# A change to a kernel

A Trainium2 kernel in raw Bass. Each change is traced through the code before it is run; then its result is given, and at the end why.

## The inputs

From the reference program:

~~~python
D_MODEL = 2048
BATCH = 1
SEQ = 256
DEPTH = 1
HEAD_DIM = 128
GRID_W = 64
Q_BLOCK = 128
A_Q_HEADS = 8
A_KV_HEADS = 2
A_GROUP = A_Q_HEADS // A_KV_HEADS
B_HEADS = 8
WIN_ROWS_MAX = 8
WIN_COLS = 16
A_WIDTH = A_Q_HEADS * HEAD_DIM
B_WIDTH = B_HEADS * HEAD_DIM
MIX_WIDTH = A_WIDTH + B_WIDTH
A_KV_WIDTH = A_KV_HEADS * HEAD_DIM
IN_WIDTH = A_WIDTH + 2 * A_KV_WIDTH + 3 * B_WIDTH
D_FF = 4 * D_MODEL
PLE_DIM = 256
ROPE_THETA = 10000.0
ROPE_AXIS_DIM = HEAD_DIM // 2
NORM_EPS = 1e-6
CTX_LEN = 256
D_CONV = D_MODEL // 2
CONV_WIDTH = 31
CONV_PAD = (CONV_WIDTH - 1) // 2
D_HGRN = D_MODEL // 2
HGRN_HEAD_DIM = 128
HGRN_HEADS = D_HGRN // HGRN_HEAD_DIM
HGRN_CHUNK = 64
D_FF_2 = 4 * D_MODEL
N_MOD = 6
EPS = 1e-6
D_IN = 5 * D_HGRN + 2 * D_CONV + 2 * D_MODEL
_drawn_inputs = setup_inputs
def setup_inputs(seed=0):
    out = dict(first_inputs(seed))
    for name, value in second_inputs(seed + 1).items():
        if name != "x":
            out[name + "_2"] = value
    return out
def setup_inputs(seed=0):
    import zlib
    import numpy as np
    out = dict(_drawn_inputs(seed))
    spreads = {}
    factors = {'q_norm': 3.73,
     'k_norm': 3.203,
     'pre_ple_norm': 5.635,
     'ctx_2': 8.0,
     'c_ctx_2': 8.0,
     'b_mod_2': 3.637,
     'norm_pre_mix_2': 5.952,
     'norm_post_mix_2': 7.9,
     'norm_pre_mlp_2': 6.643,
     'norm_post_mlp_2': 7.849,
     'conv_dw_b_2': 64.0,
     'conv_ln_g_2': 64.0,
     'conv_ln_b_2': 200.0,
     'hgrn_lb_logits_2': 8.0,
     'hgrn_norm_g_2': 8.0}
    for name, (base, spread) in spreads.items():
        noise = np.random.default_rng([zlib.crc32(name.encode()), seed]).standard_normal(out[name].shape)
        drawn = base * np.exp(spread * noise) if base else spread * noise
        out[name] = __import__('jax').numpy.asarray(drawn.astype(out[name].dtype))
    for name, factor in factors.items():
        out[name] = (out[name] * factor).astype(out[name].dtype)
    return out
~~~

## The kernel

This version passes the check below. Parts that the changes do not touch are left out, as marked.

~~~python
from contextlib import ExitStack
import numpy as np
import concourse.bass as bass
from concourse import mybir
ALU = mybir.AluOpType
ACT = mybir.ActivationFunctionType
F32 = mybir.dt.float32
F32R = mybir.dt.float32r
I8 = mybir.dt.int8
AX_X = mybir.AxisListType.X
P = 128
T = 256
TH = T // P
D = 2048
KT = D // P
NCH = 512
HD = 128
GRID = 64
ROWS = T // GRID
A_Q, A_KV, B_H = 8, 2, 8
IN1 = (A_Q + 2 * A_KV + 3 * B_H) * HD
DFF = 4 * D
PLE = 256
RPB_R, RPB_C = 15, 31
WIN = 16
EPS = 1e-6
SCALE = float(HD) ** -0.5
DH = 1024
HH = DH // HD
TAPS = 31
NSLOT = 4
# ... lines 32 to 38 stand in the diff
    [("conv_dw_w_2b", 120)],
    [("conv_dw_b_2", 8), ("conv_ln_g_2", 8), ("conv_ln_b_2", 8)],
]
COL = {}
_n = 0
for _g in VEC_GROUPS:
    for _name, _rows in _g:
        COL[_name] = _n
        _n += _rows
NCOL = _n
# ... lines 49 to 55 left out
RMS = {k: n for n, k in enumerate(["norm0", "post0", "norm1", "post1", "norm2", "post2", "normc", "norm3", "post3", "norm4",
                                   "post4"])}
def shape_constants():
# ... lines 59 to 72 left out
    ident = np.eye(P, dtype=np.float32)
# ... lines 74 to 76 left out
    split = []
    for m in LEVELS:
        first = np.array([b + i for b in range(0, P, 2 * m) for i in range(m)])
# ... lines 80 to 90 left out
        for th in range(TH):
# ... lines 92 to 99 left out
    early = np.concatenate([rope, colmask], 1)
    return {"k_small": small, "k_early": np.ascontiguousarray(early),
            "k_sums": np.ascontiguousarray(sums), "k_masks": np.ascontiguousarray(masks)}
def build(nc, I, out):
    ctx = ExitStack()
    with ctx:
# ... lines 106 to 108 left out
        def at(name, shape, dt, offset):
            size = int(np.prod(shape[1:])) * (1 if dt == I8 else 4)
            assert offset + size <= limit, (name, offset + size, limit)
            return nc.alloc_sbuf_tensor_at(name, shape, dt, offset=offset)
# ... lines 113 to 117 left out
        def sem(name):
            return ctx.enter_context(nc.semaphore(name))
        K = 1024
# ... lines 121 to 126 left out
        xhi = sb("xhi", [P, KT, T], F32R)
        xlo_at = cursor[0]
        xlo = sb("xlo", [P, KT, T], F32R)
# ... lines 130 to 134 left out
        res = sb("res", [P, TH, D], F32)
        small = sb("small", [P, 2 * P], F32)
        ident = small[:, 0:P]
        ones = small[:, P:2 * P]
        cols = sb("cols", [P, NCOL], F32)
# ... lines 140 to 147 left out
        stat = sb("stat", [P, 160], F32)
        ngain_at = cursor[0]
        ngain = sb("ngain", [P, NCH], F32)
        work_at = cursor[0]
        early = at("early", [P, 2 * TH * HD + GRID], F32, lev_at)
        rope = early[:, 0:2 * TH * HD].rearrange("p (s h d) -> p s h d", s=2, h=TH)
        colmask = early[:, 2 * TH * HD:]
        xs = at("xs", [P, TH, D], F32, work_at + 16 * K)
        yrow = at("yrow", [P, TH, D], F32, work_at)
        gbc = at("gbc", [P, D], F32, work_at + 32 * K)
        rrow = at("rrow", [P, TH, NCH], F32, work_at + 32 * K)
        sqrow = at("sqrow", [P, TH, NCH], F32, work_at + 36 * K)
        grow = at("grow", [P, TH, D], F32, work_at + 16 * K)
# ... lines 161 to 167 stand in the diff
        NA = A_Q + A_KV
        SET = NA // 2
        proj = at("proj", [P, TH, IN1], F32, work_at)
        bm = at("bm", [P, TH, B_H, T], F32, work_at + 36 * K)
        NB = B_H * RPB_R * RPB_C
        bias_rows = nc.dram_tensor("bias_rows", (GRID, NB), F32, kind="Internal").ap()
        qkT = at("qkT", [P, 26, T], F32, hhi_at)
        prob = at("prob", [P, 2, TH, T], F32, hhi_at + 26 * K)
        probT = [at("probT0", [P, TH, T], F32, hhi_at + 30 * K), at("probT1", [P, TH, T], F32, work_at + 52 * K)]
        gqk = at("gqk", [P, NA * HD], F32, hhi_at)
        rota = at("rota", [P, 2, SET * HD], F32, hhi_at + 8 * K)
# ... lines 179 to 228 left out
        ps = ctx.enter_context(nc.psum_tensor("ps", [P, 8, NCH], F32))
        TB = [4, 5]
        MB = 6
        landed = [sem(f"landed{i}") for i in range(NSLOT)]
        hi_done = sem("hi_done")
        lo_done = sem("lo_done")
        pe_done = sem("pe_done")
        acc_free = sem("acc_free")
        t_done = sem("t_done")
        t_free = sem("t_free")
        t_hi = sem("t_hi")
        x_lo = sem("x_lo")
# ... lines 241 to 247 stand in the diff
        c_exp = sem("c_exp")
        mod_out = sem("mod_out")
        half_set = sem("half_set")
        silu_done = sem("silu_done")
        m_landed = [sem(f"m_landed{i}") for i in range(MSLOT)]
        m_mul = sem("m_mul")
        m_red = sem("m_red")
        bias_copied = sem("bias_copied")
        bias_in = sem("bias_in")
        bias_done = sem("bias_done")
        gqk_in = sem("gqk_in")
# ... lines 259 to 275 left out
        ss_done = sem("ss_done")
        ms_done = sem("ms_done")
        rstd_done = sem("rstd_done")
# ... lines 279 to 341 left out
        S = {}
        for k in NORMS:
            S["xs", k] = sem(f"xs_{k}")
# ... lines 345 to 349 left out
        w_in, w_o, w_up, w_down = (pieces(I[n][0]) for n in ("w_in", "w_o", "w_up", "w_down"))
# ... lines 351 to 359 left out
        plan = {}
# ... lines 361 to 394 left out
        TURN_U = 4
# ... lines 396 to 399 left out
        def bank(g):
            return 2 * (g % 2)
        EBANK = (4, 0)
        def slots(table, first, n=8):
            return {s - first: f for s, f in table.items() if first <= s < first + n}
        def col(name, n=KT):
            return cols[:, COL[name]:COL[name] + n]
        def rows_of(x):
            return x.rearrange("(h p) n -> p h n", p=P)
        TG = {}
        tc = [0, 0]
        for name, groups, counted in (("norm0", 8, 1), ("attention", 13, 0), ("norm1", 8, 1), ("mlp1", 8 * NSB, 1),
                                      ("norm2", 8, 1), ("ple", 1, 1), ("normc", 8, 1), ("norm3", 8, 1), ("u", 4, 0),
                                      ("o2", 4, 1), ("y", 8, 1), ("norm4", 8, 1),
                                      ("mlp2", 8 * NSB, 1)):
            TG[name] = tuple(tc)
            tc = [tc[0] + groups, tc[1] + groups * counted]
        block = ctx.enter_context(nc.Block())
# ... lines 418 to 437 stand in the diff
                sp.dma_start(raw[:, s % NSLOT], src).then_inc(landed[s % NSLOT], 16)
            def chunk(w, p, col, n=8, s=0, extra=()):
                for u in range(n):
                    load(w[:, u, :, bass.ds(col, NCH)], p + u, s + u)
                    if u in extra:
                        extra[u]()
            def bias_load(n):
                r, h = n // B_H, n % B_H
                src = bass.AP(bias_rows.tensor, h * RPB_R * RPB_C + (7 - r) * RPB_C + 15,
                              [[NB - 1, GRID], [RPB_C, ROWS], [1, GRID]])
                dst = bm[GRID * (r % 2):GRID * (r % 2) + GRID, r // 2, h].rearrange("p (a b) -> p a b", a=ROWS)
                sp.dma_start(dst, src).then_inc(bias_in, 16)
            def two_biases(n):
                if n == 0:
# ... lines 452 to 461 stand in the diff
            def mod_load(i, k, q):
                sp.wait_ge(m_mul, mod_ops(i, k, q - MSLOT))
                sp.dma_start(mraw[:, q % MSLOT], w_mod[:, q % 8, :, bass.ds(mod_chunk_of(i, k, q // 8) * NCH, NCH)])\
                    .then_inc(m_landed[q % MSLOT], 16)
            def mlp(k, up, down):
                p0 = plan[k][0]
                with sp.Fori(0, NSB) as i:
                    for j, (kind, c) in enumerate(SEQ):
                        p = i * (8 * len(SEQ)) + (p0 + 8 * j)
                        extra = mod_extra(k, j, lambda q: mod_load(i, k, q))
                        if kind == "U":
                            chunk(up, p, i * D + c * NCH, extra=extra)
                        else:
                            for u in range(8):
                                src = down[:, bass.ds(i * 8 + u, 1), :, c * NCH:(c + 1) * NCH]
# ... lines 477 to 500 left out
        def _(act):
            def split(p, s):
                if isinstance(p, int) and p >= n_pieces:
                    return
                act.wait_ge(landed[s % NSLOT], (p - s % NSLOT) * 4 + 16)
                if not (isinstance(p, int) and p < NSLOT):
                    act.wait_ge(pe_done, p - (NSLOT - 1))
                nc.scalar.activation(whi[:, s % NSLOT], raw[:, s % NSLOT], ACT.Copy).then_inc(hi_done, 1)
            def chunk(p, evac=None, n=8, s=0, extra=(), held=0):
                for u in range(n):
                    if u in extra:
                        extra[u]()
                    if u < n - held:
                        split(p + (3 + u), s + 3 + u)
                if evac:
                    act.wait_ge(pe_done, p + n)
                    evac()
            def evac_to(dst, col, g, func=ACT.Copy, scale=1.0):
                def f():
                    for th in range(TH):
                        ins = nc.scalar.activation(dst[:, th, bass.ds(col, NCH)], ps[:, bank(g) + th], func, scale=scale)
                    ins.then_inc(acc_free, 1)
                return f
            def norm(k, src, wait_src, gain):
                wait_src(act)
                nc.scalar.activation(xs[:, 0], src[:, 0], ACT.Square, accum_out=stat[:, 0:1]).then_inc(ss_done, 1)
                act.wait_ge(rstd_done, RMS[k] + 1)
                nc.scalar.activation(xs[:, 0], src[:, 0], ACT.Copy, scale=stat[:, 8:9]).then_inc(S["xs", k], 1)
                t0, h0 = TG[k]
                for g in range(KT // 2):
                    act.wait_ge(t_done, t0 + g + 1)
                    for j in range(2):
                        ins = nc.scalar.activation(xhi[:, 2 * g + j], ps[:, TB[(t0 + g) % 2], j * T:(j + 1) * T], ACT.Copy,
                                                   scale=gain[:, 2 * g + j:2 * g + j + 1])
                    ins.then_inc(t_hi, 1)
            def postnorm(k, row, wait_row, gain):
# ... lines 537 to 558 stand in the diff
            def turn_out(g):
                act.wait_ge(t_done, t0 + g + 1)
                nc.scalar.activation(qkT[:, 2 * g:2 * g + 2], ps[:, TB[(t0 + g) % 2]].rearrange("p (a b) -> p a b", a=2), ACT.Copy)\
                    .then_inc(t_free, 1)
            def softmax_exp(i):
                act.wait_ge(mx_done, i + 1)
                for th in range(TH):
                    if i < B_H:
                        src, sc = prob[:, i % 2, th], 1.0
                    else:
                        src, sc = ps[:, i % 2, th * T:(th + 1) * T], SCALE
# ... lines 570 to 572 left out
                    ins = nc.scalar.activation(prob[:, i % 2, th], src, ACT.Exp, bias=stat[:, 32 + k:33 + k], scale=sc,
                                               accum_out=stat[:, 36 + k:37 + k])
# ... lines 575 to 581 left out
            def out_hi(i):
                act.wait_ge(o_done, i + 1)
                nc.scalar.activation(xhi[:, HEAD_KT[i]], ps[:, 6 + i % 2, 0:T], ACT.Copy).then_inc(o_hi, 1)
# ... lines 585 to 600 left out
            postnorm("post0", yrow, lambda e: e.wait_ge(acc_free, plan["mlp1"][1] + 2), I["post_mix_norm"][0])
            norm("norm1", res, lambda e: e.wait_ge(S["res", "post0"], 2), col("pre_mlp_norm"))
            def mlp(i, k, u0):
                p0, g0 = plan[k]
                seq, t0 = SEQ, TG[k][0]
                for j, (kind, c) in enumerate(seq):
                    def turned(c=seq[j - 1][1]):
                        for h in range(2):
                            act.wait_ge(t_done, i * 8 + (t0 + 2 * c + h + 1))
                            nc.scalar.activation(hhi[:, 4 * c + 2 * h:4 * c + 2 * h + 2],
                                                 ps[:, TB[(t0 + h) % 2]].rearrange("p (a b) -> p a b", a=2), ACT.Copy)\
                                .then_inc(t_hi, 1)
                    def relu(c=c, j=j):
# ... lines 614 to 616 left out
                        ins.then_inc(acc_free, 1)
                    chunk(i * (8 * len(seq)) + (p0 + 8 * j), relu if kind == "U" else None,
                          extra={TURN_U: turned} if j and seq[j - 1][0] == "U" else {})
            with act.Fori(0, NSB) as i:
                mlp(i, "mlp1", 0)
            postnorm("post1", yrow, lambda e: e.wait_ge(acc_free, plan["gate"][1] + 2), I["post_mlp_norm"][0])
            act.wait_ge(m_mul, mod_ops(0, "mlp2", -1))
            act.dma_start(prow[:], rows_of(I["p"][0, 0])).then_inc(p_in, 16)
# ... lines 625 to 640 left out
            def norm_mod(k, src, wait_src):
# ... lines 642 to 645 left out
                t0, h0 = TG[k]
# ... lines 647 to 654 left out
            for c in range(6):
                chunk(p0 + 8 * c, evac_to(pctx[:, c // 2], c % 2 * NCH, g0 + c, *((ACT.Copy, 1.0) if c < 2 else (ACT.Exp, -1.0))),
                      extra={5: lb_exps} if c == 0 else {})
# ... lines 658 to 674 left out
                def f():
                    for th in range(TH):
                        ins = nc.scalar.activation(dst[:, th, col:col + NCH], ps[:, bank(g) + th], ACT.Sigmoid)
                    ins.then_inc(sig_done, 1)
                return f
            def half_evac(dst, c, g, func=ACT.Copy):
                def f():
                    for th in range(TH):
                        ins = nc.scalar.activation(dst[:, c % 2, th], ps[:, bank(g) + th], func)
                    ins.then_inc(acc_free, 1)
# ... lines 685 to 802 left out
            def out_squares(pair):
# ... lines 804 to 806 left out
                for j in range(4):
                    c = (2 * pair + j % 2) * HD
                    ins = nc.scalar.activation(rows5[:, RQ, j // 2, c:c + HD], ps[:, 6, j * HD:(j + 1) * HD], ACT.Square,
                                               accum_out=stat[:, 40 + j:41 + j])
                ins.then_inc(on_sq, 1)
            def out_scaled(pair):
                act.wait_ge(on_rstd, pair + 1)
                for j in range(4):
                    c = (2 * pair + j % 2) * HD
                    ins = nc.scalar.activation(rows5[:, RQ, j // 2, c:c + HD], ps[:, 6, j * HD:(j + 1) * HD], ACT.Copy,
                                               scale=stat[:, 44 + j:45 + j])
# ... lines 818 to 856 left out
            def y_high(g):
# ... lines 858 to 861 left out
                nc.scalar.activation(xhi[:, 2 * g:2 * g + 2], ps[:, TB[(t0 + g) % 2]].rearrange("p (a b) -> p a b", a=2), ACT.Copy)\
                    .then_inc(t_hi, 1)
            def reload_rows():
                act.wait_ge(pe_done, plan["ho"][0])
                act.dma_start(res[:], scratch).then_inc(reload, 16)
# ... lines 867 to 876 left out
            def postnorm_gated(k, n, row, wait_row):
                wait_row(act)
                nc.scalar.activation(xs[:, 0], row[:, 0], ACT.Square, accum_out=stat[:, 0:1]).then_inc(ss_done, 1)
                act.wait_ge(gb_done, n + 1)
                nc.scalar.activation(gbc[:], ps[:, 0:4].rearrange("p a b -> p (a b)"), ACT.Copy).then_inc(S["gain", k], 16)
            act.wait_ge(reload, 16)
            postnorm_gated("post3", 0, yrow, lambda e: e.wait_ge(acc_free, plan["mlp2"][1] + 2))
            norm_mod("norm4", res, lambda e: e.wait_ge(S["res", "post3"], 2))
            with act.Fori(0, NSB) as i:
                mlp(i, "mlp2", 16)
            postnorm_gated("post4", 1, yrow, lambda e: e.wait_ge(acc_free, plan["end"][1] + 2))
            for th in range(TH):
                act.wait_ge(S["res", "post4"], 2)
                act.dma_start(rows_of(out[0])[:, th], res[:, th]).then_inc(out_done, 16)
            act.wait_ge(out_done, 32)
        @block.tensor
        def _(pe):
            def turn(t, parts):
                if t >= 2:
                    pe.wait_ge(t_free, t - 1)
                for c, src in parts:
                    ins = nc.tensor.transpose(ps[:, TB[t % 2], c:c + P], src, ident)
                ins.then_inc(t_done, 1)
            def norm_turn(k, g):
                turn(TG[k][0] + g, [(j * T + th * P, xs[:, th, (2 * g + j) * P:(2 * g + j + 1) * P])
                                    for j in range(2) for th in range(TH)])
            def norm(k):
                pe.wait_ge(S["xs", k], 2)
                for g in range(KT // 2):
                    norm_turn(k, g)
            def chunk(p, g, hi, lo, n=8, s=0, par=None, inserts=None):
                par = g if par is None else par
                pe.wait_ge(acc_free, g + 1)
                for u in range(n):
                    if inserts and u in inserts:
                        inserts[u]()
                    pe.wait_ge(lo_done, p + (u + 1))
                    for th in range(TH):
                        for k in range(2):
                            kt = 2 * u + k
                            for m, (a, b) in enumerate(((hi, whi), (hi, wlo), (lo, whi))):
                                ins = nc.tensor.matmul(ps[:, bank(par) + th], a[:, kt, th * P:(th + 1) * P],
                                                       b[:, (s + u) % NSLOT, k], start=(kt == 0 and m == 0),
                                                       stop=(kt == 2 * n - 1 and m == 2))
                    ins.then_inc(pe_done, 1)
            def first_chunk(p, g, turn_group, groups, ready, base):
                after = 2
                def before(u):
                    for n in range(after + 2 * u, groups if u == 2 else after + 2 * u + 2):
                        if u <= 2:
                            turn_group(n)
                    pe.wait_ge(ready, base + u + 1)
# ... lines 929 to 945 stand in the diff
            pe.wait_ge(acc_free, plan["o"][1] + 2)
            o_q, o_k = (A_Q + 2 * A_KV) * HD, (A_Q + 2 * A_KV + B_H) * HD
            o_v = o_k + B_H * HD
            t0 = TG["attention"][0]
            def turn_heads(g, a, b):
                turn(t0 + g, [(j * T + th * P, proj[:, th, c:c + HD]) for j, c in enumerate((a, b)) for th in range(TH)])
            def scores(i):
                if i >= 2:
                    pe.wait_ge(sc_free if i - 2 < B_H else exp_done, i - 1)
                q, k = (2 * i, 2 * i + 1) if i < B_H else (16 + i - B_H, 16 + A_Q + (i - B_H) // (A_Q // A_KV))
# ... lines 956 to 979 left out
            pe.wait_ge(t_free, t0 + 8)
            scores(0)
            for i in range(NHEAD + 2):
                if i + 1 == B_H:
# ... lines 984 to 986 left out
                    pe.wait_ge(t_free, t0 + 13)
# ... lines 988 to 999 left out
            pe.wait_ge(t_free, TG["mlp1"][0])
            def mlp(i, k, u0):
                p0, g0 = plan[k]
                seq, t0 = SEQ, TG[k][0]
                for j, (kind, c) in enumerate(seq):
                    def turn_hidden(c=seq[j - 1][1]):
                        pe.wait_ge(sq_done, i * 8 + (2 * (u0 + c) + 4))
                        for h in range(2):
                            pe.wait_ge(t_free, i * 8 + (t0 + 2 * c + h - 1))
# ... lines 1009 to 1025 left out
                    inserts = {3: turn_hidden} if prev == "U" else {}
# ... lines 1027 to 1251 left out
            def wo_part(u):
                for g in {2: (6,), 3: (7,)}.get(u, ()):
                    y_turn(g)
                pe.wait_ge(t_free, TG["y"][0] + u + 1)
# ... lines 1256 to 1258 left out
            def gate_rows(k, g_end):
                pe.wait_ge(mcol_done, k + 1)
                pe.wait_ge(acc_free, g_end + 2)
                for kt in range(KT):
                    ins = nc.tensor.matmul(ps[:, kt // 4, kt % 4 * P:(kt % 4 + 1) * P], mcol[:, k, kt:kt + 1].to_broadcast([P, P]),
                                           ident, start=True, stop=True)
# ... lines 1265 to 1272 left out
        def _(dve):
            steps = [0]
            def step(ins):
                steps[0] += 1
                ins.then_inc(dve_step, 1)
                dve.wait_ge(dve_step, steps[0])
            def split(p, s):
                if isinstance(p, int) and p >= n_pieces:
                    return
                dve.wait_ge(hi_done, p + 1)
                nc.vector.tensor_tensor(wlo[:, s % NSLOT], raw[:, s % NSLOT], whi[:, s % NSLOT].bitcast(F32), ALU.subtract)\
                    .then_inc(lo_done, 1)
            def chunk(p, evac=None, n=8, s=0, extra=(), held=0):
                for u in range(n):
                    if u in extra:
                        extra[u]()
                    if u < n - held:
                        split(p + (3 + u), s + 3 + u)
                if evac:
                    dve.wait_ge(pe_done, p + n)
                    evac()
            def mean_square(k, src, wait_src):
                wait_src(dve)
                nc.vector.tensor_tensor_reduce(out=xs[:, 1], in0=src[:, 1], in1=src[:, 1], scale=1.0, scalar=0.0,
                                               op0=ALU.mult, op1=ALU.add, accum_out=stat[:, 1:2]).then_inc(ss_done, 1)
                dve.wait_ge(ss_done, 2 * RMS[k] + 2)
                nc.vector.tensor_scalar(stat[:, 4:6], stat[:, 0:2], 1.0 / D, EPS, ALU.mult, ALU.add).then_inc(ms_done, 1)
            def norm(k, src, wait_src, gain):
                mean_square(k, src, wait_src)
                dve.wait_ge(rstd_done, RMS[k] + 1)
                nc.vector.tensor_scalar(xs[:, 1], src[:, 1], stat[:, 9:10], None, ALU.mult).then_inc(S["xs", k], 1)
                t0, h0 = TG[k]
                for g in range(KT // 2):
                    dve.wait_ge(t_hi, h0 + g + 1)
                    for j in range(2):
                        kt = 2 * g + j
                        ins = nc.vector.scalar_tensor_tensor(out=xlo[:, kt], in0=ps[:, TB[(t0 + g) % 2], j * T:(j + 1) * T],
                                                             scalar=gain[:, kt:kt + 1], in1=xhi[:, kt].bitcast(F32),
                                                             op0=ALU.mult, op1=ALU.subtract)
                    ins.then_inc(t_free, 1)
            def postnorm(k, row, wait_row):
                mean_square(k, row, wait_row)
                dve.wait_ge(rstd_done, RMS[k] + 1)
                dve.wait_ge(S["gain", k], 16)
                for th in range(TH):
                    nc.vector.scalar_tensor_tensor(out=xs[:, th], in0=row[:, th], scalar=stat[:, 8 + th:9 + th], in1=gbc[:],
# ... lines 1319 to 1329 stand in the diff
                ra, rb = rota[:, 0], rota[:, 1]
                h3 = pj.rearrange("p (h d) -> p h d", d=HD)
                h4 = pj.rearrange("p (h b s c) -> p h b s c", b=2, s=2, c=HD // 4)
                r4 = rb.rearrange("p (h b s c) -> p h b s c", b=2, s=2, c=HD // 4)
                s4 = rope[:, 1, th].rearrange("p (b s c) -> p b s c", b=2, s=2)
                def squares():
                    if n == 0:
                        dve.wait_ge(acc_free, plan["in"][1] + 5)
                        dve.wait_ge(gqk_in, 32)
                        dve.wait_ge(early_in, 16)
                    step(nc.vector.tensor_tensor(ra, pj, pj, ALU.mult))
                def mean_squares():
                    step(nc.vector.tensor_reduce(stat[:, 16:16 + SET], ra.rearrange("p (h d) -> p h d", d=HD), AX_X, ALU.add))
                    nc.vector.tensor_scalar(stat[:, 16:16 + SET], stat[:, 16:16 + SET], 1.0 / HD, EPS, ALU.mult, ALU.add)\
                        .then_inc(qk_ss, 1)
                def norm_heads():
                    dve.wait_ge(qk_rstd, n + 1)
                    step(nc.vector.tensor_tensor(h3, h3, stat[:, 24:24 + SET].unsqueeze(2).to_broadcast([P, SET, HD]), ALU.mult))
                def gain():
                    step(nc.vector.tensor_tensor(pj, pj, gqk[:, w:w + SET * HD], ALU.mult))
                def by_cos():
                    nc.vector.tensor_tensor(ra.rearrange("p (h d) -> p h d", d=HD), h3,
                                            rope[:, 0, th].unsqueeze(1).to_broadcast([P, SET, HD]), ALU.mult)
                def by_sin(s):
                    ins = nc.vector.tensor_tensor(r4[:, :, :, s], h4[:, :, :, 1 - s],
                                                  s4[:, :, s].unsqueeze(1).to_broadcast([P, SET, 2, HD // 4]), ALU.mult)
                    if s == 1:
                        step(ins)
                def total():
                    nc.vector.tensor_tensor(pj, ra, rb, ALU.add).then_inc(rope_done, 1)
                    dve.wait_ge(rope_done, n + 1)
# ... lines 1361 to 1367 stand in the diff
                if i < B_H:
                    if i >= 2:
                        dve.wait_ge(pt_done, i - 1)
                    ins = nc.vector.scalar_tensor_tensor(out=prob[:, i % 2], in0=ps[:, i % 2].rearrange("p (a b) -> p a b", a=TH),
                                                         scalar=SCALE, in1=bm[:, :, i], op0=ALU.mult, op1=ALU.add)
                    ins.then_inc(sc_free, 1)
                    dve.wait_ge(sc_free, i + 1)
                    step(nc.vector.tensor_reduce(stat[:, k:k + 2], prob[:, i % 2], AX_X, ALU.max))
                    s = -1.0
                else:
                    step(nc.vector.tensor_reduce(stat[:, k:k + 2], ps[:, i % 2].rearrange("p (a b) -> p a b", a=TH), AX_X, ALU.max))
                    s = -SCALE
                nc.vector.tensor_scalar(stat[:, k:k + 2], stat[:, k:k + 2], s, None, ALU.mult).then_inc(mx_done, 1)
# ... lines 1381 to 1387 left out
            def out_lo(i):
                dve.wait_ge(o_hi, i + 1)
                nc.vector.tensor_tensor(xlo[:, HEAD_KT[i]], ps[:, 6 + i % 2, 0:T], xhi[:, HEAD_KT[i]].bitcast(F32), ALU.subtract)\
# ... lines 1391 to 1395 left out
                if 1 <= i <= NHEAD:
                    normalise(i - 1)
                if i >= 3:
                    out_lo(i - 3)
            p0, g0 = plan["o"]
# ... lines 1401 to 1411 stand in the diff
            dve.wait_ge(macc_clear, 1)
            def mod_product(i, k, q):
                dve.wait_ge(m_landed[q % MSLOT], i * (32 * MPER[k]) + (32 * M0[k] + 4 * q + 16 - 4 * (q % MSLOT)))
                if q % 8 == 0:
                    dve.wait_ge(m_red, i * MPER[k] + (M0[k] + q // 8 + (1 if k == "mlp1" else 2)))
                vs = range(2 if k == "mlp1" and q // 8 in MCTX else 1)
                for h in range(2):
                    kt = 2 * (q % 8) + h
# ... lines 1420 to 1427 left out
            def mlp(i, k):
                p0, g0 = plan[k]
                seq, (t0, h0) = SEQ, TG[k]
                for j, (kind, c) in enumerate(seq):
                    def turned(c=seq[j - 1][1]):
                        for h in range(2):
                            dve.wait_ge(t_hi, i * 8 + (h0 + 2 * c + h + 1))
                            kt = 4 * c + 2 * h
                            nc.vector.tensor_tensor(hlo[:, kt:kt + 2], ps[:, TB[(t0 + h) % 2]].rearrange("p (a b) -> p a b", a=2),
                                                    hhi[:, kt:kt + 2].bitcast(F32), ALU.subtract).then_inc(t_free, 1)
                    def down(c=c, j=j):
# ... lines 1439 to 1441 left out
                        ins.then_inc(acc_free, 1)
                    prev = seq[j - 1][0] if j else None
                    chunk(i * (8 * len(seq)) + (p0 + 8 * j), down if kind == "D" else None,
                          extra={**mod_extra(k, j, lambda q: mod_product(i, k, q)), **({TURN_U: turned} if prev == "U" else {})})
            with dve.Fori(0, NSB) as i:
                mlp(i, "mlp1")
            postnorm("post1", yrow, lambda e: e.wait_ge(acc_free, plan["gate"][1] + 2))
# ... lines 1449 to 1453 left out
            nc.vector.tensor_tensor(modT[:, 0:NX, 1], mps[:, 0:NX, 1], bmod[:, 0:NX], ALU.add).then_inc(mod_out, 1)
            norm("norm2", res, lambda e: e.wait_ge(S["res", "post1"], 2), col("pre_ple_norm"))
            t0, h0 = TG["ple"]
            dve.wait_ge(t_hi, h0 + 1)
            nc.vector.tensor_tensor(hlo[:, 0:2], ps[:, TB[t0 % 2]].rearrange("p (a b) -> p a b", a=2),
                                    hhi[:, 0:2].bitcast(F32), ALU.subtract).then_inc(t_free, 1)
# ... lines 1460 to 1463 left out
            dve.wait_ge(acc_free, plan["ple"][1] + 2)
            p0, g0 = plan["ple"]
            for c in range(4):
                def gated(c=c):
# ... lines 1468 to 1470 left out
                    ins.then_inc(acc_free, 1)
                chunk(p0 + c, gated, n=1, s=c)
            postnorm("post2", yrow, lambda e: e.wait_ge(acc_free, plan["ctx"][1] + 2))
            dve.wait_ge(mod_out, 1)
            for n, (part, c, gain) in enumerate(((1, 0, "norm_pre_mix_2"), (1, 1, "norm_pre_mix_2"), (4, 0, "norm_pre_mlp_2"))):
                nc.vector.scalar_tensor_tensor(out=mcol[:, n], in0=modT[:, part * KT:(part + 1) * KT, c], scalar=1.0, in1=col(gain),
                                               op0=ALU.add, op1=ALU.mult).then_inc(mcol_done, 1)
            nc.vector.tensor_tensor(mcol[:, 3], modT[:, 2 * KT:3 * KT, 0], col("norm_post_mix_2"), ALU.mult).then_inc(mcol_done, 1)
            dve.wait_ge(mcol_done, 4)
            def norm_mod(k, src, wait_src, gain, shift):
                mean_square(k, src, wait_src)
                dve.wait_ge(rstd_done, RMS[k] + 1)
                nc.vector.tensor_scalar(xs[:, 1], src[:, 1], stat[:, 9:10], None, ALU.mult).then_inc(S["xs", k], 1)
                t0, h0 = TG[k]
# ... lines 1485 to 1488 left out
                for g in range(KT // 2):
# ... lines 1490 to 1492 left out
                    for j in range(2):
                        kt = 2 * g + j
# ... lines 1495 to 1685 left out
                    def f(c=c):
                        s = slice(c * NCH, (c + 1) * NCH)
                        nc.vector.tensor_tensor(dst[:, :, s], ps[:, bank(g0 + c):bank(g0 + c) + 2], dst[:, :, s], ALU.mult).then_inc(acc_free, 1)
                        if add_to is not None:
                            dve.wait_ge(acc_free, g0 + c + 3)
                            nc.vector.tensor_tensor(add_to[:, :, s], add_to[:, :, s], dst[:, :, s], ALU.add).then_inc(merged, 1)
# ... lines 1692 to 1722 left out
                nc.gpsimd.tensor_tensor(res[:, 0], res[:, 0], xs[:, 0], ALU.add).then_inc(S["res", k], 1)
# ... lines 1724 to 1808 left out
    I = {name: nc.dram_tensor(name, a.shape, mybir.dt.from_np(a.dtype), kind="ExternalInput").ap()
         for name, a in arrays.items()}
# ... lines 1811 to 1814 left out
~~~

## The check

Each version is built for the chip and then run in the instruction-level simulator with its race detector on. The run must end, and the outputs must be finite and agree with the reference within bounds. A version can fail by a data race, a semaphore race, a deadlock, NaN or inf, wrong values, a read of memory that it has not written, or a refusal by the build. The simulator fills memory that was never written with NaN and refuses most reads of bytes that still belong to an earlier tile. The race detector takes semaphore waits and drains, with what follows from them, as order. Queue order serves between TensorE's matmuls and transposes, except in the row-tile case below; on another engine it does not order a compute instruction's write after an earlier compute instruction's read, whatever the distance. It also counts as data races, when nothing orders them, two engines on one PSUM bank and 32-partition quadrant, reads included; two matmuls from different row tiles of one tiling mode into one bank and quadrant; and two Pool instructions in which different Q7 cores both read or both write the same 16 partitions, the cores being counted from each operand's start partition. A wait on an engine's compute instruction covers its earlier compute instructions. Most reads of SBUF or PSUM bytes last written under another tensor's name are refused, padding included.

## Change 1, to the kernel above

~~~diff
--- before.py
+++ after.py
@@ -32,7 +32,8 @@
 NMOD = 6
 FAR = -1e30
 VEC_GROUPS = [
-    [("pre_mix_norm", 16), ("pre_mlp_norm", 16), ("pre_ple_norm", 16), ("norm_pre_mix_2", 16),
+    [("pre_mix_norm", 16)],
+    [("pre_mlp_norm", 16), ("pre_ple_norm", 16), ("norm_pre_mix_2", 16),
      ("norm_pre_mlp_2", 16), ("norm_post_mix_2", 16), ("norm_post_mlp_2", 16)],
     [("b_mod_2", 96), ("c_2", 16), ("c_ctx_2", 16)],
     [("conv_dw_w_2a", 128)],
@@ -161,7 +162,8 @@
         crow = at("crow", [P, TH, D], F32, hhi_at)
         hrow = at("hrow", [P, TH, D], F32, hlo_at)
         prow = at("prow", [P, TH, PLE], F32, work_at + 48 * K)
-        vecs = at("vecs", [P, len(VEC_GROUPS), P], F32, work_at + 48 * K)
+        vecs = at("vecs", [P, len(VEC_GROUPS), P], F32, work_at + 52 * K)
+        xjunk = [at("xjunk0", [P, D], F32, work_at + 4 * K), at("xjunk1", [P, D], F32, work_at + 22 * K)]
         MSLOT = 4
         mraw = at("mraw", [P, MSLOT, 2, NCH], F32, work_at + 40 * K)
         macc = at("macc", [P, 2, 3, NCH], F32, lev_at)
@@ -241,7 +243,8 @@
         dve_step = sem("dve_step")
         small_in = sem("small_in")
         early_in = sem("early_in")
-        x_in = sem("x_in")
+        x_in = [sem("x_in0"), sem("x_in1")]
+        gain_in = sem("gain_in")
         vec_in = sem("vec_in")
         vec_turned = sem("vec_turned")
         vec_cols = sem("vec_cols")
@@ -418,20 +421,28 @@
         @block.sync
         def _(sp):
             sp.dma_start(small[:], I["k_small"]).then_inc(small_in, 16)
-            for gi, group in enumerate(VEC_GROUPS):
-                r = 0
-                for name, rows in group:
-                    if name == "conv_dw_w_2a":
-                        src = I["conv_dw_w_2"][0].rearrange("a (b p) -> (a b) p", p=P)[0:128]
-                    elif name == "conv_dw_w_2b":
-                        src = I["conv_dw_w_2"][0].rearrange("a (b p) -> (a b) p", p=P)[128:248]
-                    elif name == "c_ctx_2":
-                        src = I[name].rearrange("(b p) -> b p", p=P)
-                    else:
-                        src = I[name][0].rearrange("(b p) -> b p", p=P)
-                    sp.dma_start(vecs[r:r + rows, gi, :], src).then_inc(vec_in, 16)
-                    r += rows
-            sp.dma_start(early[:], I["k_early"]).then_inc(early_in, 16)
+            sp.dma_start(vecs[0:KT, 0, :], I["pre_mix_norm"][0].rearrange("(b p) -> b p", p=P)).then_inc(gain_in, 16)
+            def vector_loads():
+                for gi, group in enumerate(VEC_GROUPS):
+                    r = 0
+                    for name, rows in group if gi else ():
+                        if name == "conv_dw_w_2a":
+                            src = I["conv_dw_w_2"][0].rearrange("a (b p) -> (a b) p", p=P)[0:128]
+                        elif name == "conv_dw_w_2b":
+                            src = I["conv_dw_w_2"][0].rearrange("a (b p) -> (a b) p", p=P)[128:248]
+                        elif name == "c_ctx_2":
+                            src = I[name].rearrange("(b p) -> b p", p=P)
+                        else:
+                            src = I[name][0].rearrange("(b p) -> b p", p=P)
+                        sp.dma_start(vecs[r:r + rows, gi, :], src).then_inc(vec_in, 16)
+                        r += rows
+            def attention_loads():
+                sp.dma_start(early[:], I["k_early"]).then_inc(early_in, 16)
+                sp.dma_start(bias_rows, bass.AP(I["rel_pos_bias"].tensor, 0, [[0, GRID], [1, NB]])).then_inc(bias_copied, 16)
+                sp.dma_start(gqk[:, 0:A_Q * HD].rearrange("p (h d) -> p h d", d=HD),
+                             bass.AP(I["q_norm"].tensor, 0, [[0, P], [0, A_Q], [1, HD]])).then_inc(gqk_in, 16)
+                sp.dma_start(gqk[:, A_Q * HD:].rearrange("p (h d) -> p h d", d=HD),
+                             bass.AP(I["k_norm"].tensor, 0, [[0, P], [0, A_KV], [1, HD]])).then_inc(gqk_in, 16)
             def load(src, p, s):
                 if not (isinstance(p, int) and p < NSLOT):
                     sp.wait_ge(lo_done, p - (NSLOT - 1))
@@ -452,10 +463,11 @@
                     sp.wait_ge(bias_copied, 16)
                 bias_load(n)
                 bias_load(n + 1)
-            chunk(w_in, 0, 0)
-            for c in (1, 2):
-                chunk(w_in, 8 * c, c * NCH, extra={u: (lambda n=16 * (c - 1) + 2 * u: two_biases(n)) for u in range(8)})
-            with sp.Fori(3, IN1 // NCH) as i:
+            chunk(w_in, 0, 0, extra={4: vector_loads})
+            chunk(w_in, 8, NCH, extra={0: attention_loads})
+            for c in (2, 3):
+                chunk(w_in, 8 * c, c * NCH, extra={u: (lambda n=16 * (c - 2) + 2 * u: two_biases(n)) for u in range(8)})
+            with sp.Fori(4, IN1 // NCH) as i:
                 chunk(w_in, i * 8, i * NCH)
             with sp.Fori(0, 4) as i:
                 chunk(w_o, i * 8 + plan["o"][0], i * NCH)
@@ -537,22 +549,44 @@
                 wait_row(act)
                 act.dma_start(gbc[:], gain.partition_broadcast(P)).then_inc(S["gain", k], 16)
                 nc.scalar.activation(xs[:, 0], row[:, 0], ACT.Square, accum_out=stat[:, 0:1]).then_inc(ss_done, 1)
-            act.dma_start(res[:], rows_of(I["x"][0])).then_inc(x_in, 16)
-            act.dma_start(bias_rows, bass.AP(I["rel_pos_bias"].tensor, 0, [[0, GRID], [1, NB]])).then_inc(bias_copied, 16)
-            act.dma_start(gqk[:, 0:A_Q * HD].rearrange("p (h d) -> p h d", d=HD),
-                          bass.AP(I["q_norm"].tensor, 0, [[0, P], [0, A_Q], [1, HD]])).then_inc(gqk_in, 16)
-            act.dma_start(gqk[:, A_Q * HD:].rearrange("p (h d) -> p h d", d=HD),
-                          bass.AP(I["k_norm"].tensor, 0, [[0, P], [0, A_KV], [1, HD]])).then_inc(gqk_in, 16)
-            for u in range(3):
-                split(u, u)
+            for h in range(2):
+                act.dma_start(res[:, :, h * (D // 2):(h + 1) * (D // 2)],
+                              rows_of(I["x"][0])[:, :, h * (D // 2):(h + 1) * (D // 2)]).then_inc(x_in[h], 16)
+            gain0 = col("pre_mix_norm")
+            def x_high(g):
+                t0 = TG["norm0"][0]
+                act.wait_ge(t_done, t0 + g + 1)
+                for j in range(2):
+                    kt = 2 * g + j
+                    ins = nc.scalar.activation(xhi[:, kt], ps[:, TB[(t0 + g) % 2], j * T:(j + 1) * T], ACT.Copy, scale=gain0[:, kt:kt + 1])
+                ins.then_inc(t_hi, 1)
+            def x_square():
+                act.wait_ge(x_in[0], 16)
+                act.wait_ge(x_in[1], 16)
+                nc.scalar.activation(xjunk[0][:], res[:, 0], ACT.Square, accum_out=stat[:, 0:1]).then_inc(ss_done, 1)
+            def c_exps():
+                act.wait_ge(vec_cols, 2)
+                nc.scalar.activation(stat[:, 64:96], cols[:, COL["c_2"]:COL["c_2"] + 32], ACT.Exp, scale=-1.0).then_inc(c_exp, 1)
+            def evac_scaled(dst, col, g, k):
+                def f():
+                    act.wait_ge(rstd_done, RMS[k] + 1)
+                    for th in range(TH):
+                        ins = nc.scalar.activation(dst[:, th, bass.ds(col, NCH)], ps[:, bank(g) + th], ACT.Copy,
+                                                   scale=stat[:, 8 + th:9 + th])
+                    ins.then_inc(acc_free, 1)
+                return f
+            p0, g0 = plan["in"]
             act.wait_ge(vec_cols, 1)
-            nc.scalar.activation(stat[:, 64:96], cols[:, COL["c_2"]:COL["c_2"] + 32], ACT.Exp, scale=-1.0).then_inc(c_exp, 1)
-            norm("norm0", res, lambda e: e.wait_ge(x_in, 16), col("pre_mix_norm"))
-            p0, g0 = plan["in"]
-            with act.Fori(0, 4) as i:
-                for c in range(2):
-                    chunk(i * 16 + (8 * c + p0), evac_to(proj, i * (2 * NCH) + c * NCH, g0 + c))
-            chunk(p0 + 64, evac_to(proj, 8 * NCH, g0 + 8))
+            split(0, 0)
+            x_high(0)
+            x_high(1)
+            split(1, 1)
+            x_high(2)
+            split(2, 2)
+            for c in range(IN1 // NCH):
+                chunk(p0 + 8 * c, evac_scaled(proj, c * NCH, g0 + c, "norm0"),
+                      extra={0: {1: lambda: x_high(3), 2: lambda: x_high(4), 3: lambda: x_high(5), 4: lambda: x_high(6),
+                                 5: lambda: x_high(7), 6: x_square}, 2: {0: c_exps}}.get(c, {}))
             act.wait_ge(pe_done, plan["o"][0])
             t0 = TG["attention"][0]
             act.wait_ge(rope_done, 4)
@@ -929,17 +963,37 @@
                 for n in range(after):
                     turn_group(n)
                 chunk(p, g, xhi, xlo, inserts={u: (lambda u=u: before(u)) for u in range(8)})
+            def turn_vectors(first, last):
+                c = sum(n for group in VEC_GROUPS[:first] for _, n in group)
+                for gi, group in enumerate(VEC_GROUPS[first:last], first):
+                    rows = sum(n for _, n in group)
+                    ins = nc.tensor.transpose(ps[:, MB, c:c + rows], vecs[0:rows, gi, :], ident[0:rows, 0:rows])
+                    c += rows
+                ins.then_inc(vec_turned, 1)
+            def x_turn(g):
+                pe.wait_ge(x_in[g // 4], 16)
+                turn(TG["norm0"][0] + g, [(j * T + th * P, res[:, th, (2 * g + j) * P:(2 * g + j + 1) * P])
+                                          for j in range(2) for th in range(TH)])
+            def x_part(u):
+                if u + 2 < 8:
+                    x_turn(u + 2)
+                pe.wait_ge(t_free, TG["norm0"][0] + u + 1)
+            def other_vectors():
+                pe.wait_ge(vec_in, 16 * sum(len(g) for g in VEC_GROUPS[1:]))
+                pe.wait_ge(vec_cols, 1)
+                turn_vectors(1, len(VEC_GROUPS))
+            p0, g0 = plan["in"]
             pe.wait_ge(small_in, 16)
-            pe.wait_ge(vec_in, 16 * sum(len(g) for g in VEC_GROUPS))
-            c = 0
-            for gi, group in enumerate(VEC_GROUPS):
-                rows = sum(n for _, n in group)
-                ins = nc.tensor.transpose(ps[:, MB, c:c + rows], vecs[0:rows, gi, :], ident[0:rows, 0:rows])
-                c += rows
-            ins.then_inc(vec_turned, 1)
-            p0, g0 = plan["in"]
-            pe.wait_ge(S["xs", "norm0"], 2)
-            first_chunk(p0, g0, lambda n: norm_turn("norm0", n), 8, t_free, TG["norm0"][0])
+            pe.wait_ge(gain_in, 16)
+            turn_vectors(0, 1)
+            x_turn(0)
+            x_turn(1)
+            chunk(p0, g0, xhi, xlo, inserts={u: (lambda u=u: x_part(u)) for u in range(8)})
+            chunk(p0 + 8, g0 + 1, xhi, xlo, inserts={2: other_vectors})
+            chunk(p0 + 16, g0 + 2, xhi, xlo)
+            with pe.Fori(0, 3) as i:
+                for c in (3, 4):
+                    chunk(i * 16 + (8 * c + p0), i * 2 + (g0 + c), xhi, xlo, par=g0 + c)
             with pe.Fori(0, 4) as i:
                 for c in (1, 2):
                     chunk(i * 16 + (8 * c + p0), i * 2 + (g0 + c), xhi, xlo, par=g0 + c)
@@ -1319,11 +1373,43 @@
                                                    op0=ALU.mult, op1=ALU.mult).then_inc(S["scaled", k], 1)
                 dve.wait_ge(S["scaled", k], 2)
                 nc.vector.tensor_tensor(res[:, 1], res[:, 1], xs[:, 1], ALU.add).then_inc(S["res", k], 1)
-            for u in range(3):
-                split(u, u)
+            gain0, n0 = col("pre_mix_norm"), COL["pre_mix_norm"]
+            def x_low(g):
+                t0, h0 = TG["norm0"]
+                dve.wait_ge(t_hi, h0 + g + 1)
+                for j in range(2):
+                    kt = 2 * g + j
+                    ins = nc.vector.scalar_tensor_tensor(out=xlo[:, kt], in0=ps[:, TB[(t0 + g) % 2], j * T:(j + 1) * T],
+                                                         scalar=gain0[:, kt:kt + 1], in1=xhi[:, kt].bitcast(F32),
+                                                         op0=ALU.mult, op1=ALU.subtract)
+                ins.then_inc(t_free, 1)
+            def x_mean_square():
+                dve.wait_ge(x_in[0], 16)
+                dve.wait_ge(x_in[1], 16)
+                nc.vector.tensor_tensor_reduce(out=xjunk[1][:], in0=res[:, 1], in1=res[:, 1], scale=1.0, scalar=0.0,
+                                               op0=ALU.mult, op1=ALU.add, accum_out=stat[:, 1:2]).then_inc(ss_done, 1)
+                dve.wait_ge(ss_done, 2 * RMS["norm0"] + 2)
+                nc.vector.tensor_scalar(stat[:, 4:6], stat[:, 0:2], 1.0 / D, EPS, ALU.mult, ALU.add).then_inc(ms_done, 1)
+            def other_columns():
+                dve.wait_ge(vec_turned, 2)
+                nc.vector.tensor_copy(cols[:, KT:NCOL], ps[:, MB, KT:NCOL]).then_inc(vec_cols, 1)
+            def silu_columns():
+                dve.wait_ge(c_exp, 1)
+                cc, ce = cols[:, COL["c_2"]:COL["c_2"] + 32], stat[:, 64:96]
+                step(nc.vector.tensor_scalar(ce, ce, 1.0, None, ALU.add))
+                step(nc.vector.reciprocal(ce, ce))
+                nc.vector.tensor_tensor(ce, ce, cc, ALU.mult).then_inc(silu_done, 1)
+            assert n0 == 0
             dve.wait_ge(vec_turned, 1)
-            nc.vector.tensor_copy(cols[:], ps[:, MB]).then_inc(vec_cols, 1)
-            norm("norm0", res, lambda e: e.wait_ge(x_in, 16), col("pre_mix_norm"))
+            nc.vector.tensor_copy(cols[:, 0:KT], ps[:, MB, 0:KT]).then_inc(vec_cols, 1)
+            split(0, 0)
+            x_low(0)
+            x_low(1)
+            split(1, 1)
+            x_low(2)
+            split(2, 2)
+            in_extra = {0: {1: lambda: x_low(3), 2: lambda: x_low(4), 3: lambda: x_low(5), 4: lambda: x_low(6), 5: lambda: x_low(7),
+                            6: x_mean_square}, 1: {4: other_columns}, 3: {1: silu_columns}}
             def rotate(n):
                 th, w = n // 2, (n % 2) * SET * HD
                 pj = proj[:, th, w:w + SET * HD]
@@ -1361,7 +1447,7 @@
                 return dict(enumerate([squares, mean_squares, norm_heads, gain, by_cos, lambda: by_sin(0), lambda: by_sin(1), total]))
             p0, g0 = plan["in"]
             for c in range(IN1 // NCH):
-                chunk(p0 + 8 * c, extra=rotate(c - 4) if 4 <= c < 8 else {})
+                chunk(p0 + 8 * c, extra=rotate(c - 4) if 4 <= c < 8 else in_extra.get(c, {}))
             def score_max(i):
                 dve.wait_ge(sc_done, i + 1)
                 k = 32 + 2 * (i % 2)
@@ -1401,11 +1487,6 @@
             with dve.Fori(0, 2) as i:
                 for c in range(2):
                     chunk(i * 16 + (8 * c + p0))
-            dve.wait_ge(c_exp, 1)
-            cc, ce = cols[:, COL["c_2"]:COL["c_2"] + 32], stat[:, 64:96]
-            step(nc.vector.tensor_scalar(ce, ce, 1.0, None, ALU.add))
-            step(nc.vector.reciprocal(ce, ce))
-            nc.vector.tensor_tensor(ce, ce, cc, ALU.mult).then_inc(silu_done, 1)
             dve.wait_ge(silu_done, 1)
             postnorm("post0", yrow, lambda e: e.wait_ge(acc_free, plan["mlp1"][1] + 2))
             norm("norm1", res, lambda e: e.wait_ge(S["res", "post0"], 2), col("pre_mlp_norm"))
~~~

### Trace

1. Hunks in order.
 - VEC_GROUPS: `pre_mix_norm` alone becomes group 0; the other groups shift by one. COL order is unchanged, so NCOL is unchanged.
 - `vecs` moves from work_at+48K to work_at+52K, with one more group; `xjunk` takes work_at+4K and work_at+22K, 8 KiB each.
 - `x_in` becomes two semaphores; `gain_in` is new.
 - sync: gain load, then vector loads at u=4 of chunk 0, then early, bias and gqk loads at u=0 of chunk 1; biases move to chunks 2 and 3; the Fori starts at 4.
 - act: x in two column halves; raw x is transposed and scaled by gain only; the row scale rstd moves to `evac_scaled`; chunks are unrolled.
 - pe: turns of `res`, vector turns in two parts, first chunks unrolled, a Fori of 3.
 - dve: `x_low`, `x_mean_square`, `other_columns`, `silu_columns`; the silu block leaves its later place.

2. Group sizes and PSUM MB. Group 0 has 16 rows. Group 1 has 16*6 = 96, then 128, 128, 120, 24. Total 16+96+128+128+120+24 = 512 = NCOL, one bank. `ident[0:rows, 0:rows]` matches each `vecs[0:rows, gi]`. `turn_vectors(1, 6)` starts at c=16. Is the split copy whole? `cols[:, 0:16]`, then `cols[:, KT:NCOL]`: yes. The fp32 transposes write disjoint columns, and nothing accumulates there.

3. MB bank between PE and DVE. The first DVE copy increments vec_cols to 1; PE waits `vec_cols, 1` before the second turns. DVE waits `vec_turned, 2` before the second copy. Later users of bank 6 (out heads, modulation) follow through lo_done and pe_done chains, because `other_columns` precedes the DVE splits of chunk 1.

4. Vector loads. `vec_in` counts 16*sum(len) for groups 1 on, and `for name, rows in group if gi else ()` parses as iterating over `(group if gi else ())`, with r reset. The counts agree. `gain_in` 16 covers group 0, partitions 0:16.

5. Space and overlap of vecs: 6 groups*512 B = 3 KiB at 52K..55K. The region from work_at holds proj (TH*IN1*4 = 2*4608*4 = 36 KiB, 0..36K), bm (B_H*T*TH*4 = 16 KiB, 36K..52K), probT1 at 52K (2 KiB). Do bias loads into bm now meet vecs? bm ends at 52K and vecs begins at 52K: no. probT1 shares bytes with vecs but is first written in attention, after PE finished the turns; DVE or ACT gets there through pe_done. The old end was 48K+2.5K; probT1 already reaches 54K, so 55K adds at most 1 KiB beyond a known tenant; mraw at 40K spans 4*2*512*4 = 16 KiB, up to 56K. The limit holds.

6. xjunk against proj. xjunk0 covers 4K..12K, xjunk1 22K..30K. proj per th is 18 KiB: th 0 is 0..18K, th 1 is 18K..36K. xjunk0 lies in proj th 0 columns 1024..3071, chunks 2 to 5. xjunk1 begins 4K into th 1: columns 1024..3071, the same chunks. The first writers of proj are ACT evacuations. ACT `x_square` writes xjunk0 and ACT `evac_scaled` later writes it: write after write on one engine, and `rstd_done` stands between, which depends on ms_done and ss_done 2, so on the square. xjunk1 is written by DVE; its ss_done increment precedes rstd_done. Ordered. Does any read of proj come before a proj write under that name? Chunks 2 to 5 cover those bytes before rotate, which waits `acc_free, plan["in"][1] + 5`.

 Rotate needs A_Q+A_KV heads = 10*128 = 1280 columns, chunks 0..2; satisfied at five groups done.

7. rstd for norm0. Who makes rstd_done? The left-out lines hold a gpsimd or other engine's pow on `stat[:, 4:6]` into stat 8:10, keyed to ms_done. RMS["norm0"] = 0, so a wait of 1. ss_done goes to 2 with one increment each from ACT and DVE. Stat 8:10 is read by ACT in evacs 0..8; the next rstd write comes after post0 ms_done, much later.

8. `S["xs", "norm0"]` is no longer incremented. Its PE wait, `pe.wait_ge(S["xs", "norm0"], 2)`, is removed. `x_in` as a single semaphore: any use elsewhere in the unseen lines would break the build; the printed users all index it. `half` in left-out lines is not shown to use it.

9. x load and its half turns. Half 0 holds columns 0..1023, kt 0..7, g 0..3; `x_in[g // 4]` agrees. `early` stands at lev_at. gqk at hhi_at, 1280*4 = 5 KiB; it moves to sync at chunk 1; nobody else in the first phase uses those bytes. Is `bias_copied` still before bias loads? `two_biases` waits it when n==0; both are on SP now, with the wait kept.

10. Turn pacing. PE: x_turn(0), x_turn(1) need no t_free when t0=0. Inside chunk at u=0: `x_turn(2)` waits t_free 1, then waits t_free 1. u=1: x_turn(3) waits t_free 2. u=5: x_turn(7) waits 6. u=7: waits t_free 8. ACT must provide t_hi: split(0), x_high(0), x_high(1), split(1), x_high(2), split(2), then chunk 0: u=0 split 3, u=1 x_high(3), split 4, and so on to x_high(7) at u=5.
 Trial: split(p) for p>=4 waits pe_done p-3. Split 4 (u=1) needs pe_done 1: matmul of u=0 needs t_free 1, lo_done 1. x_high(3) before it needs t_done 4 from x_turn(3), at PE u=1 after u=0's matmuls. PE u=0: x_turn(2) needs t_free 1, given by DVE x_low(0). Fine. ACT x_high(4) at u=2 needs x_turn(4) in PE u=2, which needs t_free 3 and u=1 matmuls, lo_done 2. DVE split(1) follows x_low(1). Good. x_high(7) at u=5 needs PE u=5's turn, after u=4 matmuls: lo_done 5, pieces 0..4. DVE has split 4 at its u=1. No cycle.

11. x_square at ACT u=6, then split 9 (waits pe_done 6). DVE's mean square at u=6 waits ss_done 2, then goes on to split 9. ACT's square precedes ACT split 9, so no circle. ACT chunk 0 ends with `pe_done, 8`, then rstd_done.

 Is stat or res racing? PE and ACT both only read res.

12. c_exps at ACT chunk 2 u=0 waits vec_cols 2. DVE other_columns at chunk 1 u=4 waits vec_turned 2, from PE chunk 1 u=2, which waits vec_in. SP must issue the vec loads: chunk 0 u=4, after `load` u=4, which needs lo_done 1. Before PE 10's matmuls: PE needs lo_done 11 only after. DVE by u=4 of chunk 1 did splits up to 8+3+3 = 14, needing hi_done 15 → ACT split 14 needs pe_done 11. PE u=2 of chunk 1 (piece 10) gives pe_done 11 after the insert; insert needs vec loads only. ACT before split 14: chunk 0 evac (pe_done 8, rstd). No cycle.

 PE chunk 1 waits `acc_free, g+1` with g0+1: an initial offset is in the left-out setup; two pairs, alternating banks.

13. PE loop coverage: chunks 0,1,2, then Fori(0,3) with c 3,4 gives 3..8. Total 9 = IN1/NCH. par = g0+c, stepping 2 keeps parity. Afterwards, the diff context shows `with pe.Fori(0, 4) as i: for c in (1, 2)` still following, with no minus sign. 14. Is that surviving loop the w_o loop? Old code: `first_chunk(p0, g0, …)` was chunk 0, and `Fori(0, 4)` with c 1, 2 gave chunks 1..8, with the same `p0, g0 = plan["in"]`. The next line is `pe.wait_ge(acc_free, plan["o"][1] + 2)`, the attention start. So it is the input projection's loop, and p0, g0 are still those of "in". Step 13's total of 9 is corrected: PE now runs 17 chunks, chunks 1..8 twice, while SP, ACT and DVE handle 9.

15. Consequence, by numbers. With plan["in"] at 0, the first rerun trip i=0, c=1 waits `acc_free, 2` and `lo_done, 9`..16, all met long ago (lo_done reached 72). Nothing holds PE. It writes `bank(1)` = 2 and 3. Chunk 7's evacuation reads banks 2 and 3 on ACT; PE's last wait for chunk 8 was `acc_free` 9, which in the alternating scheme covers evacuation 6, not 7. Chunk 8's evacuation itself waits pe_done 72 and reads banks 0, 1 while rerun c=2 writes `bank(2)` = 0, 1 with a wait of 3. PE writes and ACT reads on one bank and quadrant are unordered; the Trainium skill, in its PSUM page, makes that a collision.

16. Weights too: after pe_done 72, ACT split(75) waits `pe_done` 72 and writes `whi[:, 3]` while the rerun reads slot 3 for u=3. That is a second unordered pair. pe_done climbs to 136, so every later pe_done wait is met 64 pieces early. A hang is not needed for the failure: later PE waits, on acc_free and lo_done, count other engines' work.

17. Weighing. The remaining pieces (vector turns, silu order, xjunk, bias timing) closed. The leftover PE loop races on every schedule with ACT's evacuation of chunk 8, with no wait between them; wrong values would come after. The forecast is that the race detector stops on a PSUM or weight-slot data race between TensorE and ScalarE or VectorE near the end of the input projection.

Verdict before the run: it fails with a data race (chance of passing: 4 in 100).

### Result

The version failed with a data race.

~~~text
RaceCondition: Single-core race (core 0)
READ(whi_50) without proper synchronization with prior op WRITE(whi_50) which is Activation instruction #109, but this READ is only synchronized with Activation instructions through #108.
Prior Instruction I-2677 : ACT Activation wait:S[pe_done]>=69 out=[dt.float32r@whi_50_set:[[4096, 128], [1, 1024]]] in=[dt.float32@raw_49_set:[[4096, 128], [1, 1024]], 0, 1, 0] func=ActivationFunctionType.Copy  update:S[hi_done]++1
Current Instruction I-6146 :  PE Matmult wait:S[lo_done]>=R[PE_tmp_6143] out=[dt.float32@ps_set+1024:[[4096, 128], [1, 512]]] in=[dt.float32r@whi_50_set:[[4096, 128], [1, 512]], dt.float32r@xhi_52_set:[[4096, 128], [1, 128]]] start_tensor_calc=True stop_tensor_calc=False tile_size=(128, 128) tile_position=(0, 0) 
~~~

## Trying a fix

Steps 14 to 16 found it: the surviving loop `pe.Fori(0, 4)` reruns the input chunks. The READ of `whi` slot 0 into `ps_set+1024` (bank 2) is its first trip; the WRITE waiting `pe_done` 69 is `split` of piece 72. Delete that loop.

~~~diff
--- before.py
+++ after.py
@@ -995,7 +995,4 @@
                 for c in (3, 4):
                     chunk(i * 16 + (8 * c + p0), i * 2 + (g0 + c), xhi, xlo, par=g0 + c)
-            with pe.Fori(0, 4) as i:
-                for c in (1, 2):
-                    chunk(i * 16 + (8 * c + p0), i * 2 + (g0 + c), xhi, xlo, par=g0 + c)
             pe.wait_ge(acc_free, plan["o"][1] + 2)
             o_q, o_k = (A_Q + 2 * A_KV) * HD, (A_Q + 2 * A_KV + B_H) * HD
~~~

TensorE then runs chunks 0, 1, 2 and 3 to 8, nine in all, so `pe_done` stands at 72 when the attention part begins, as the other engines count. The message's read disappears with the loop. The early phase already ran up to this point without a report. The risk left is a later fault that this race hid, in a reader of `cols` or `stat` in lines left out. Chance of passing: 90 in 100.

The patched version passed the check.

The run confirms that the deleted loop was the fault and that the nine remaining chunks on TensorE match the other engines; the patched version was not run on a chip. The patch cures the fault: it adds no wait and gives up no part of the change, since those chunks already run above the deleted lines. The later fault that the forecast allowed for did not appear in the check.

## Why change 1 failed

The deciding rule, that waits or drains, with what follows from them, must order a write on one engine and a read of the same bytes on another, is in the check. Before the change this loop was the sole run of chunks 1 to 8, so its waits named the right pieces. The rerun's waits name old pieces, and none covers the new split.

A chip is exposed too: the Trainium skill's architecture page calls unsynchronised concurrent access to the same memory a real hazard.

The trace in hindsight. Step 14 decided it, correcting step 13. The slot race was found, but with the wrong split and ranked behind PSUM.
- Step 16: "ACT split(75)": chunk 8 ends at 64+3+7 = 74; the exposed writes in the printed chunks are splits 72 to 74, slots 0 to 2. Where 75 runs is left out.
- Step 15: evacuation 7 is called unordered, but it precedes ACT split 67, which PE awaits through `lo_done` 68. Only evacuation 8 against rerun c=2 stays open; no run reported it, and it is absent from the patched version.
- Step 6: "five groups done": by the printed `+ 2` waits the count starts at 2, so 5 means three groups, which still cover the 1280 columns. That wait does not put chunks 3 to 5 before `rotate`, as the step has it, but `rotate` reads none of their columns.
- Step 3: "precedes the DVE splits of chunk 1": splits 11 to 14 come first.
- Step 12: "insert needs vec loads only": `other_vectors` also waits `vec_cols` 1, which the first DVE copy gives.

The pass settles step 10's pacing in the simulator. Steps 7 and 8 rested partly on left-out lines.

To carry over. When a loop is unrolled or split on one engine, check that the old loop is gone and that every engine sharing the piece counters covers the same number of chunks. Monotonic waits do not hold back a repeated loop.
